# A change to a kernel

A Trainium2 kernel in raw Bass. Each change is traced through the code before it is run; then its result is given, and at the end why.

## The inputs

From the reference program:

~~~python
D_MODEL = 1024
BATCH = 1
SEQ = 512
DEPTH = 1
MIX_WIDTH = D_MODEL
ATTN_WIDTH = D_MODEL // 2
HGRN_WIDTH = MIX_WIDTH - ATTN_WIDTH
DIFF_HEADS = 4
DIFF_VDIM = ATTN_WIDTH // DIFF_HEADS
DIFF_QK = DIFF_VDIM // 2
Q_BLOCK = 128
HGRN_HEADS = 4
HGRN_DIM = HGRN_WIDTH // HGRN_HEADS
HGRN_CHUNK = 64
PEER_HEADS = 8
N_KEYS = 128
N_EXPERTS = N_KEYS * N_KEYS
PEER_TOPK = 16
PEER_QDIM = 256
PEER_QHALF = PEER_QDIM // 2
PEER_TOKEN_BLOCK = 128
N_MOD = 6
EPS = 1e-6
SPLIT_SIZES = [DIFF_HEADS * 2 * DIFF_QK, DIFF_HEADS * 2 * DIFF_QK, ATTN_WIDTH,
               HGRN_WIDTH, HGRN_WIDTH, HGRN_WIDTH, HGRN_WIDTH]
IN_COLS = sum(SPLIT_SIZES)
SPLIT_POINTS = [int(v) for v in np.cumsum(SPLIT_SIZES)[:-1]]
kernel_name = "hybrid_diffattn_hgrn2_peer_block"
_drawn_inputs = setup_inputs
def setup_inputs(seed: int = 0) -> dict:
    key = jax.random.key(seed)
    ks = jax.random.split(key, 20)
    f32 = jnp.float32
    D = D_MODEL
    nrm = lambda k, shp, s: jax.random.normal(k, shp, f32) * s
    gain = lambda k, shp: 1.0 + 0.02 * jax.random.normal(k, shp, f32)
    return {
        "x": nrm(ks[0], (BATCH, SEQ, D), 1.0),
        "c": nrm(ks[1], (BATCH, D), 1.0),
        "w_ada": nrm(ks[2], (DEPTH, D, N_MOD * D), 0.5 * D ** -0.5),
        "b_ada": nrm(ks[3], (DEPTH, N_MOD * D), 0.02),
        "g_pre_mix": gain(ks[4], (DEPTH, D)),
        "g_post_mix": gain(ks[5], (DEPTH, D)),
        "g_pre_ffn": gain(ks[6], (DEPTH, D)),
        "g_post_ffn": gain(ks[7], (DEPTH, D)),
        "w_in": nrm(ks[8], (DEPTH, D, IN_COLS), D ** -0.5),
        "lam_qk": nrm(ks[9], (DEPTH, 4, DIFF_QK), 0.1),
        "g_diff_sub": gain(ks[10], (DEPTH, DIFF_VDIM)),
        "lb_theta": nrm(ks[11], (DEPTH + 1, HGRN_WIDTH), 0.1),
        "g_hgrn_out": gain(ks[12], (DEPTH, HGRN_DIM)),
        "w_out": nrm(ks[13], (DEPTH, MIX_WIDTH, D), MIX_WIDTH ** -0.5),
        "w_pq": nrm(ks[14], (DEPTH, D, PEER_HEADS * PEER_QDIM), D ** -0.5),
        "sub_keys": nrm(ks[15], (DEPTH, PEER_HEADS, 2, N_KEYS, PEER_QHALF), PEER_QHALF ** -0.5),
        "expert_u": nrm(ks[16], (DEPTH, N_EXPERTS, D), D ** -0.5),
        "expert_v": nrm(ks[17], (DEPTH, N_EXPERTS, D), D ** -0.5),
    }
def setup_inputs(seed=0):
    import zlib
    import numpy as np
    out = dict(_drawn_inputs(seed))
    spreads = {}
    factors = {'g_post_ffn': 8.0, 'lam_qk': 3.484, 'lb_theta': 4.566, 'g_hgrn_out': 3.08}
    for name, (base, spread) in spreads.items():
        noise = np.random.default_rng([zlib.crc32(name.encode()), seed]).standard_normal(out[name].shape)
        drawn = base * np.exp(spread * noise) if base else spread * noise
        out[name] = __import__('jax').numpy.asarray(drawn.astype(out[name].dtype))
    for name, factor in factors.items():
        out[name] = (out[name] * factor).astype(out[name].dtype)
    return out
~~~

## The kernel

This version passes the check below. Parts that the changes do not touch are left out, as marked.

~~~python
from contextlib import ExitStack
import concourse.bass as bass
from concourse import mybir
F32 = mybir.dt.float32
F32R = mybir.dt.float32r
BF16 = mybir.dt.bfloat16
U32 = mybir.dt.uint32
ALU = mybir.AluOpType
ACT = mybir.ActivationFunctionType
AX_X = mybir.AxisListType.X
P = 128
D = 1024
S = 512
TT = S // P
KC = D // P
HEADS = 4
HD = 128
QK = 64
W4 = HEADS * S
PH = 8
TOPK = 16
NKEY = 128
# ... lines 23 to 27 left out
RAW = 4
SPLIT = (2, 4)
UNIT = 1024
JG = 4
GROUPS = NKEY // JG
TB = 32
NTB = S // TB
class Steps:
    def __init__(self, sem):
        self.sem = sem
        self.n = 0
    def then(self, eng, ins):
        self.n += 1
        ins.then_inc(self.sem, 1)
        eng.wait_ge(self.sem, self.n)
class LoopSteps:
    def __init__(self, sem, i, each):
        self.sem, self.i, self.each = sem, i, each
        self.n = 0
    def then(self, eng, ins):
        self.n += 1
        ins.then_inc(self.sem, 1)
        eng.wait_ge(self.sem, self.i * self.each + self.n)
    def done(self):
        assert self.n == self.each, self.n
class Memory:
    pass
def build(nc, a):
    with ExitStack() as outer:
        m = Memory()
        def sb(name, shape, dt=F32, stack=outer):
            return stack.enter_context(nc.sbuf_tensor(name, shape, dt))
        def sem(name):
            return outer.enter_context(nc.semaphore(name))
        m.sb, m.sem = sb, sem
        m.psum = [outer.enter_context(nc.psum_tensor(f"bank{i}", [P, 512], F32)) for i in range(8)]
# ... lines 64 to 66 left out
        m.ident = sb("ident", [P, P])
# ... lines 68 to 71 left out
        m.mod = sb("mod", [P, 48])
        m.bada = sb("bada", [P, 48])
        m.gains = sb("gains", [P, 4, KC])
        m.cact = sb("cact", [P, KC])
        m.scale = sb("norm_scale", [P, KC])
        m.rowg = sb("rowg", [P, 2, D])
        m.ss = sb("sumsq", [P, TT])
        m.rstd = sb("rstd", [P, TT])
        m.rows = sb("rows", [P, TT, D])
        m.unit_landed = [sem(f"unit_landed{i}") for i in range(RAW)]
        m.unit_hi = sem("unit_hi")
        m.unit_lo = sem("unit_lo")
        m.unit_used = sem("unit_used")
        m.unit_evac = sem("unit_evac")
# ... lines 86 to 89 left out
        m.actT = sb("actT", [P, 2, KC, S], F32R)
# ... lines 91 to 98 left out
        m.v_raw = sb("v_raw", [P, JG, D])
        m.early_in = sb("early_in", [P, JG, S])
        m.u_landed = sem("u_landed")
# ... lines 102 to 123 stand in the diff
            act.wait_ge(m.unit_landed[u], k * 16 + (n0 // RAW + 1) * 16)
            if not (first and n0 == 0 and u < m.split):
                act.wait_ge(m.unit_used, i + (n0 - m.split + 1 + u))
            nc.scalar.activation(hl[:, 0, u % m.split, :], raw[:, u, :], ACT.Copy).then_inc(m.unit_hi, 1)
    body(0, 0, True)
    if count > RAW:
        with act.Fori(1, count // RAW) as k:
            body(k * RAW, k, False)
def unit_lo(nc, dve, m, raw, hl, u, n):
    dve.wait_ge(m.unit_hi, n + 1)
    nc.vector.tensor_tensor(hl[:, 1, u % m.split, :], raw[:, u, :], hl[:, 0, u % m.split, :].bitcast(F32),
                            ALU.subtract).then_inc(m.unit_lo, 1)
PASSES = ((0, 0), (0, 1), (1, 0))
def column_units_pe(nc, pe, m, hl, n0, e0, count, piece_lo=None):
    def body(i, first):
        for u in range(RAW):
            pe.wait_ge(m.unit_lo, i + (n0 + 1 + u))
            if not (first and e0 == 0 and u < 2):
                pe.wait_ge(m.unit_evac, i + (e0 - 1 + u))
            bank = m.psum[u % 2]
            for kc in range(KC):
                if piece_lo is not None and first and u == 0:
                    pe.wait_ge(piece_lo, kc + 1)
                for j, (a, b) in enumerate(PASSES):
                    last = nc.tensor.matmul(bank[:], hl[:, a, u % m.split, kc * P:(kc + 1) * P],
                                            m.actT[:, b, kc, :], start=(kc == 0 and j == 0),
                                            stop=(kc == KC - 1 and j == 2))
            last.then_inc(m.unit_used, 1)
# ... lines 152 to 154 left out
def column_units_dve(nc, dve, m, raw, hl, dst, n0, e0, count):
    def body(i, last):
        for u in range(RAW):
            if not (last and u == RAW - 1):
                unit_lo(nc, dve, m, raw, hl, (u + 1) % RAW, i + (n0 + u + 1))
            dve.wait_ge(m.unit_used, i + (n0 + u + 1))
            nc.vector.tensor_copy(dst[:, bass.ds(i * S + u * S, S)], m.psum[u % 2][:]).then_inc(m.unit_evac, 1)
# ... lines 162 to 164 left out
def row_units_pe(nc, pe, m, hl, n0, e0, groups, piece_lo=None):
    def body(g, parity, first):
        for u in range(RAW):
            pe.wait_ge(m.unit_lo, g * RAW + (n0 + 1 + u))
            if piece_lo is not None and first:
                pe.wait_ge(piece_lo, 2 * u + 2)
            for t in range(TT):
                if u == 0 and not first:
                    pe.wait_ge(m.unit_evac, g * TT + (e0 - TT + t + 1))
                for c in range(2):
                    kc = 2 * u + c
                    for j, (a, b) in enumerate(PASSES):
                        last = nc.tensor.matmul(m.psum[4 + t][:], m.actT[:, a, kc, t * P:(t + 1) * P],
                                                hl[:, b, u % m.split, c * S:(c + 1) * S],
                                                start=(kc == 0 and j == 0), stop=(kc == KC - 1 and j == 2))
            last.then_inc(m.unit_used, 1)
# ... lines 181 to 187 stand in the diff
        for u in range(RAW):
            if not (g == groups - 1 and u == RAW - 1) and not (g == 0 and u + 1 < done):
                unit_lo(nc, dve, m, raw, hl, (u + 1) % RAW, g * RAW + (n0 + u + 1))
# ... lines 191 to 197 stand in the diff
ADA_SLOTS = 4
ADA_FIRST = 16 // ADA
ADA_PE = (0, 6)
ADA_DVE = [c for c in range(ADA_FIRST) if c not in ADA_PE]
ADA_POOL = 32 // ADA
def ada_pe(nc, pe, m, c):
    pe.wait_ge(m.ada_landed[c % ADA_SLOTS], 16 * (c // ADA_SLOTS + 1))
    for n in range(ADA):
        col = c * ADA + n
        for kc in range(KC):
# ... lines 208 to 216 stand in the diff
        ins = nc.vector.scalar_tensor_tensor(out, w[:, :, kc], m.cact[:, kc:kc + 1], out, ALU.mult, ALU.add)
        if kc < KC - 1:
            m.dve.then(dve, ins)
    ins.then_inc(m.ada_dved, 1)
def sum_partitions(nc, m, out, rows):
    return nc.tensor.matmul(out, rows, m.ones[:, 0:1], start=True, stop=True)
def ada_pool(nc, pool, m, acc, st, slot, landed, i):
    w = m.wada[:, slot]
    pool.wait_ge(m.ada_landed[slot], landed)
    st.then(pool, nc.gpsimd.tensor_tensor(w, w, m.cact[:].unsqueeze(1).unsqueeze(3).to_broadcast([P, ADA, KC, P]),
                                          ALU.mult))
    st.then(pool, nc.gpsimd.tensor_tensor(w[:, :, 0:4], w[:, :, 0:4], w[:, :, 4:8], ALU.add))
    st.then(pool, nc.gpsimd.tensor_tensor(w[:, :, 0:2], w[:, :, 0:2], w[:, :, 2:4], ALU.add))
    nc.gpsimd.tensor_tensor(acc[:, bass.ds(i * ADA, ADA), :], w[:, :, 0], w[:, :, 1], ALU.add
                            ).then_inc(m.ada_pooled, 1)
def norm_stats(nc, act, m, x, scratch, rows_ready, out_sem):
    for t in range(TT):
        rows_ready(act, t)
        m.act.then(act, nc.scalar.activation(scratch, x[:, t, :], ACT.Square, accum_out=m.ss[:, t:t + 1]))
    nc.scalar.activation(m.rstd[:], m.ss[:], ACT.Sqrt, bias=m.eps[:, 0:1], scale=1.0 / D).then_inc(out_sem, 1)
def norm_rows_dve(nc, dve, m, x, xn, stats, stats_n, xn_ready):
    dve.wait_ge(stats, stats_n)
# ... lines 239 to 246 stand in the diff
            if dc == 0 and xn_ready is not None:
                pe.wait_ge(xn_ready, t + 1)
# ... lines 249 to 256 stand in the diff
        modulate(nc, m, piece[:, dc % 2, :], m.psum[banks + dc % 2][:], modulated, sh, dc).then_inc(bank_free, 1)
        act.wait_ge(bank_free, dc + 1)
        nc.scalar.activation(actT[:, 0, dc, :], piece[:, dc % 2, :], ACT.Copy).then_inc(hi_ready, 1)
def modulate(nc, m, out, x, modulated, sh, dc):
# ... lines 261 to 268 stand in the diff
def stage_project(nc, a, m):
    m.keep = ExitStack()
# ... lines 271 to 276 stand in the diff
    m.ada_used, m.ada_dved, m.ada_pooled = m.sem("ada_used"), m.sem("ada_dved"), m.sem("ada_pooled")
    m.kk = m.wada[:, 2].rearrange("p a k n -> p (a k n)")
    m.restart = m.wada[:, 3].rearrange("p a k n -> p (a k n)")[:, 0:W4 // 2].bitcast(BF16)
    q = m.projT[:, 2 * W4:3 * W4]
    f = m.projT[:, 3 * W4:4 * W4]
    theta = m.small[:, 4 * QK:4 * QK + 2 * HEADS]
    with ExitStack() as own:
        x = m.rows
        m.actT = m.sb("actT1", [P, 2, KC, S], F32R, own)
        xn = m.projN[:, 0:TT * D].rearrange("p (t d) -> p t d", t=TT)
        raw = m.sb("raw1", [P, RAW, UNIT], F32, own)
# ... lines 288 to 294 stand in the diff
        small = m.sem("small_landed")
        ident_ready = m.sem("ident_ready")
        const_ready = m.sem("const_ready")
        c_ready = m.sem("c_ready")
        stats = m.sem("stats1")
        xn_ready = m.sem("xn_ready1")
        transposed = m.sem("transposed1")
        bank_free = m.sem("bank_free1")
        hi_ready = m.sem("hi_ready1")
        piece_lo = m.sem("piece_lo1")
        scale_ready = m.sem("scale_ready1")
# ... lines 306 to 312 stand in the diff
            for t in range(TT):
                sp.dma_start(x[:, t, :], a.x[t * P:(t + 1) * P, :]).then_inc(x_landed[t], 16)
                if t == 0:
                    sp.dma_start(m.cact[:], a.c).then_inc(small, 16)
                    sp.dma_start(m.bada[:], a.b_ada).then_inc(small, 16)
                    sp.dma_start(m.gains[:], a.gains).then_inc(small, 16)
            for c in range(ADA_FIRST):
# ... lines 320 to 322 left out
                elif before >= 0:
                    sp.wait_ge(m.ada_dved, ADA_DVE.index(before) + 1)
                sp.dma_start(m.wada[:, c % ADA_SLOTS], a.w_ada[c]).then_inc(m.ada_landed[c % ADA_SLOTS], 16)
            sp.dma_start(m.small[:], a.small).then_inc(small_landed, 16)
            def two_chunks(k, done):
                c = ADA_FIRST + 2 * done
                if isinstance(k, int) and k + done == 0:
                    sp.wait_ge(m.ada_used, len(ADA_PE))
                    sp.wait_ge(m.ada_dved, len(ADA_DVE))
# ... lines 332 to 343 left out
        def _(pool):
# ... lines 345 to 348 left out
            nc.gpsimd.tensor_copy(m.ident_bf[:], m.ident[:]).then_inc(ident_ready, 1)
# ... lines 350 to 353 left out
            pool.wait_ge(first_summed, 1)
            st = LoopSteps(ada_step, 0, 6)
            for i in range(2):
                ada_pool(nc, pool, m, acc, st, 2 + i, 48, i)
            st.done()
            pool.wait_ge(m.ada_pooled, 2)
# ... lines 360 to 370 stand in the diff
            act.wait_ge(small, 48)
            nc.scalar.activation(m.cact[:], m.cact[:], ACT.Silu).then_inc(c_ready, 1)
            norm_stats(nc, act, m, x, scratch[:], lambda e, t: e.wait_ge(x_landed[t], 16), stats)
            for dc in range(KC):
                act.wait_ge(transposed, dc + 1)
                nc.scalar.activation(xT[:, dc, :], m.psum[dc % 2][:], ACT.Copy).then_inc(bank_free, 1)
            for u in range(2):
                act.wait_ge(m.unit_landed[u], 16)
                nc.scalar.activation(hl[:, 0, u, :], raw[:, u, :], ACT.Copy).then_inc(m.unit_hi, 1)
            act.wait_ge(bank_free, KC)
            act.wait_ge(scale_ready, 1)
            for dc in range(KC):
                if dc >= 2:
                    act.wait_ge(piece_lo, dc - 1)
                modulate(nc, m, piece[:, dc % 2, :], xT[:, dc, :], True, 0, dc).then_inc(evened, 1)
                act.wait_ge(evened, dc + 1)
                nc.scalar.activation(m.actT[:, 0, dc, :], piece[:, dc % 2, :], ACT.Copy).then_inc(hi_ready, 1)
# ... lines 388 to 391 left out
            act.wait_ge(m.unit_evac, 16)
            nc.scalar.activation(f, f, ACT.Sigmoid).then_inc(sig_ready, 1)
            nc.scalar.activation(q, q, ACT.Silu).then_inc(sig_ready, 1)
            units_hi(nc, act, m, raw, hl, 16 + RAW, RAW)
            act.wait_ge(gate_ready, 1)
            nc.scalar.activation(f, f, ACT.Ln).then_inc(log_ready, 1)
            units_hi(nc, act, m, raw, hl, 16 + 2 * RAW, RAW)
        @block.vector
        def _(dve):
# ... lines 401 to 407 stand in the diff
            nc.vector.scalar_tensor_tensor(m.scale[:], m.mod[:, 8:16], 1.0, m.gains[:, 0, :],
                                           ALU.add, ALU.mult).then_inc(scale_ready, 1)
            split_dve(nc, dve, m.actT, piece, hi_ready, piece_lo)
            column_units_dve(nc, dve, m, raw, hl, m.projT, 0, 0, 16)
# ... lines 412 to 414 left out
            def gates_of_recurrence(g):
                V = nc.vector
                if g == 0:
                    dve.wait_ge(sig_ready, 2)
                    m.dve.then(dve, V.tensor_scalar(m.lb[:, 1, :], m.lb[:, 0, :], -1.0, 1.0, ALU.mult, ALU.add))
                    for h in range(HEADS):
                        fh = f[:, h * S:(h + 1) * S]
                        last = V.tensor_scalar(fh, fh, m.lb[:, 1, h:h + 1], m.lb[:, 0, h:h + 1], ALU.mult, ALU.add)
                    m.dve.then(dve, last)
                    dve.wait_ge(m.ada_pooled, 2)
                    V.tensor_scalar(m.kk, f, -1.0, 1.0, ALU.mult, ALU.add).then_inc(gate_ready, 1)
                elif g == 1:
                    dve.wait_ge(log_ready, 1)
# ... lines 428 to 435 stand in the diff
            pe.wait_ge(c_ready, 1)
            ada_pe(nc, pe, m, 0)
            transpose_pe(nc, pe, m, xn, 0, xn_ready, bank_free, transposed)
            def sums_of_dve(some):
                for i in some:
                    pe.wait_ge(m.ada_dved, i + 1)
                    for n in range(ADA):
                        col = ADA_DVE[i] * ADA + n
                        last = sum_partitions(nc, m, m.psum[7][:, col:col + 1], acc[:, i * ADA + n, :])
# ... lines 445 to 447 left out
            ada_pe(nc, pe, m, 6)
            sums_of_dve(range(3, len(ADA_DVE))).then_inc(first_summed, 1)
# ... lines 450 to 459 stand in the diff
OWN_REF = 3
CHUNK = P
NCH = S // CHUNK
STEPS_A = HEADS * TT
LEVEL_AT = 8
LEVEL_END = LEVEL_AT + HEADS * len(LEVELS) // 2
# ... lines 466 to 468 left out
def stage_mix(nc, a, m):
    with ExitStack() as own:
        def sb(name, shape, dt=F32):
            return m.sb(name, shape, dt, own)
        cat = m.rows
        q = m.projT[:, 2 * W4:3 * W4]
        f = m.projT[:, 3 * W4:4 * W4]
        av = m.projN[:, 0:TT * S].rearrange("p (t n) -> p t n", t=TT)
        hi = m.projN[:, TT * S:2 * TT * S].rearrange("p (t n) -> p t n", t=TT)
# ... lines 478 to 484 stand in the diff
        state = sb("state", [P, NCH - 1, HEADS * HD])
        prob = sb("prob", [P, 2, S])
# ... lines 487 to 494 left out
        Z = sb("Z", [P, 2, 2])
        rz = sb("rz", [P, 2, 2])
        ss = sb("ss2", [P, 2, TT, HEADS])
        small = m.small
        lam = small[:, 0:4 * QK]
# ... lines 500 to 505 stand in the diff
        scores = m.sem("scores")
        bias_ready = m.sem("bias_ready")
# ... lines 508 to 524 left out
        squares = m.sem("squares")
# ... lines 526 to 581 left out
        def _(act):
            A = nc.scalar.activation
# ... lines 584 to 586 left out
            for n in range(STEPS_A + 1):
                if n < STEPS_A:
# ... lines 589 to 592 left out
                    for j in range(2):
                        A(prob[:, j, 0:k], m.psum[2 * (n % 2) + j][:, 0:k], ACT.Exp, bias=nbias[:, n % 2, j:j + 1],
                          scale=QK ** -0.5, accum_out=Z[:, n % 2, j:j + 1]).then_inc(probs_ready, 1)
# ... lines 596 to 631 left out
        def _(dve):
# ... lines 633 to 650 left out
            for n in range(STEPS_A + 2):
# ... lines 652 to 672 left out
                if item is not None:
# ... lines 674 to 683 left out
                    else:
# ... lines 685 to 687 left out
                        e = E[:, SLOT_E[item], :].rearrange("p (n c) -> p n c", c=2 * h)
                        ref = bv[:, :, h - 1:h].to_broadcast([P, W4 // (2 * h), 2 * h])
                        V.tensor_tensor(e, bv, ref, ALU.subtract).then_inc(diff_ready, 1)
                if n >= 2:
                    o = n - 2
# ... lines 693 to 698 stand in the diff
                    level_copies(n)
            for n in range(NCH - 1):
                dve.wait_ge(kv_done, n + 1)
# ... lines 702 to 705 left out
                else:
# ... lines 707 to 710 left out
                    V.tensor_tensor(st, st, kv, ALU.add).then_inc(state_ready, 1)
            def inverse_norms(half):
                dve.wait_ge(roots, half + 1)
                V.reciprocal(ss[:, half], ss[:, half]).then_inc(inverses, 1)
                dve.wait_ge(inverses, half + 1)
            def sum_squares(half, t):
                dve.wait_ge(squares, half * TT + t + 1)
# ... lines 718 to 736 left out
        def _(pe):
# ... lines 738 to 740 left out
            def level_matmuls(n):
                for u in range(2 * (n - LEVEL_AT), 2 * (n - LEVEL_AT) + 2):
# ... lines 743 to 746 left out
                    for c in range(NCH):
                        at = slice(h * S + c * CHUNK, h * S + (c + 1) * CHUNK)
# ... lines 749 to 751 left out
            for n in range(STEPS_A + 2):
                if n < STEPS_A:
# ... lines 754 to 757 left out
                    for j in range(2):
                        part = slice(j * QK, (j + 1) * QK)
                        bank = m.psum[2 * (n % 2) + j]
# ... lines 761 to 764 left out
                if n >= 2:
# ... lines 766 to 768 left out
                    if o >= 1:
                        pe.wait_ge(attn_read, o)
                    for kb in range(t + 1):
# ... lines 772 to 778 stand in the diff
                    pe.wait_ge(mixed_ready, o + 1)
                    if o >= 1:
                        pe.wait_ge(mixedT_ready, o)
                    for kb in range(o % TT + 1):
                        last = T.transpose(m.psum[4][:, kb * P:(kb + 1) * P], mixed[:, o % 2, kb * P:(kb + 1) * P],
                                           m.ident[:])
# ... lines 785 to 803 left out
            for t in range(NCH):
                if t >= 1:
                    pe.wait_ge(state_ready, t)
                for h in range(HEADS):
                    at = slice(h * S + t * CHUNK, h * S + (t + 1) * CHUNK)
# ... lines 809 to 815 left out
def stage_join(nc, a, m):
    h2T = m.actT
    with ExitStack() as own:
        m.actT = m.sb("catT", [P, 2, KC, S], F32R, own)
        catT = m.actT
        raw, hl = m.raw, m.hl
        x = m.sb("x3", [P, TT, D], F32, own)
        piece = m.sb("piece3", [P, 2, S], F32, own)
        scratch = m.sb("scratch3", [P, D], F32, own)
        gcol = m.sb("gcol", [P, 2, KC], F32, own)
        diag = m.sb("diag", [P, 2 * KC, P], F32, own)
        y = m.rows[:].rearrange("p t d -> p (t d)").rearrange("p (g t n) -> p t g n", g=2, t=TT)
        sem = m.sem
        x_landed = sem("x_again_landed")
        diag_ready, row_ready = sem("diag_ready"), sem("row_ready")
        cat_tr, cat_free, cat_lo, cat_hi = sem("cat_tr"), sem("cat_free"), sem("cat_lo"), sem("cat_hi")
        stats = sem("stats3")
        x2_ready, x2_stored = sem("x2_ready"), sem("x2_stored")
        stats_b, xn_ready = sem("stats3b"), sem("xn_ready3")
        transposed, bank_free, hi_ready, piece_lo = sem("tr3"), sem("free3"), sem("hi3"), sem("lo3")
# ... lines 836 to 851 stand in the diff
            sp.wait_ge(x2_ready, TT)
            sp.dma_start(a.x2, x[:]).then_inc(x2_stored, 16)
            sp.wait_ge(x2_stored, 16)
        @block.gpsimd
        def _(pool):
            for u in range(RAW):
                pool.wait_ge(m.unit_hi, n0 + 8 + u + 1)
                nc.gpsimd.tensor_tensor(hl[:, 1, u, :], raw[:, u, :], hl[:, 0, u, :].bitcast(F32), ALU.subtract
                                        ).then_inc(m.unit_lo, 1)
        @block.scalar
        def _(act):
            A = nc.scalar.activation
            def hi(n, landed):
                u = n % RAW
# ... lines 866 to 884 stand in the diff
                act.wait_ge(m.unit_used, n0 + n - RAW + 1)
                hi(n, (rounds + n // RAW + 1) * 16)
            norm_stats(nc, act, m, x, scratch[:], lambda e, t: e.wait_ge(x2_ready, t + 1), stats_b)
            split_act(nc, act, m, h2T, 4, piece, transposed, bank_free, piece_lo, hi_ready, True, 24)
# ... lines 889 to 927 stand in the diff
    m.evacs += 8
    m.actT = h2T
# ... lines 930 to 934 left out
def candidate_sums(eng, out, first, second):
    at = 0
    for a0, a1, n in ROWS:
        c = a1 - a0
        o = out[:, :, at:at + c * n].rearrange("p h (a b) -> p h a b", a=c)
        last = eng.tensor_tensor(o, first[:, :, a0:a1].unsqueeze(3).to_broadcast([P, TT, c, n]),
# ... lines 941 to 943 left out
def stage_select(nc, a, m):
    with ExitStack() as own:
        def sb(name, shape, dt=F32):
            return m.sb(name, shape, dt, own)
        qT = sb("qT", [P, RAW, S])
        keys = sb("keys", [P, HJ * NKEY])
        raw, hl = m.raw, m.hl
# ... lines 951 to 971 left out
        sem = m.sem
        keys_landed = sem("keys_landed")
# ... lines 974 to 980 left out
        n0, e0 = m.units, m.evacs
# ... lines 982 to 984 left out
        def _(sp):
            sp.dma_start(keys[:], a.keys).then_inc(keys_landed, 16)
            units_load(nc, sp, m, a.w_pq, raw, n0, HJ, done=RAW)
            def body(i, first):
                for u in range(RAW):
                    sp.wait_ge(m.unit_lo, i + (n0 + HJ - RAW + 1 + u))
                    sp.dma_start(raw[:, u, :], a.u[bass.ds(i + u, 1), :, :].rearrange("a p f -> p (a f)")
                                 ).then_inc(m.unit_landed[u], 16)
                    if not (first and u < 2):
                        sp.wait_ge(m.unit_evac, i + (e0 + HJ + u - 1))
                        sp.dma_start(a.early[bass.ds(i + (u - 2), 1), :, :].rearrange("a p f -> p (a f)"),
                                     early[:, u % 2, :]).then_inc(early_stored[u % 2], 16)
# ... lines 997 to 1032 left out
        def _(act):
            def hi(i, k, u):
                act.wait_ge(m.unit_landed[u], k * 16 + (n0 // RAW + 1) * 16)
                act.wait_ge(m.unit_used, i + (n0 - m.split + 1 + u))
                nc.scalar.activation(hl[:, 0, u % m.split, :], raw[:, u, :], ACT.Copy).then_inc(m.unit_hi, 1)
# ... lines 1038 to 1145 left out
        def _(pe):
            def unit(i, u, first):
                pe.wait_ge(m.unit_lo, i + (n0 + 1 + u))
                if not (first and u < 2):
                    pe.wait_ge(m.unit_evac, i + (e0 - 1 + u))
                bank = m.psum[u % 2]
                for kc in range(KC):
                    for j, (x, z) in enumerate(PASSES):
                        last = nc.tensor.matmul(bank[:], hl[:, x, u % m.split, kc * P:(kc + 1) * P],
                                                m.actT[:, z, kc, :], start=(kc == 0 and j == 0),
# ... lines 1156 to 1161 stand in the diff
                for t in range(TT):
                    last = nc.tensor.matmul(m.psum[2 + u % RAW][:, t * P:(t + 1) * P],
                                            qT[:, u % RAW, t * P:(t + 1) * P],
                                            keys[:, bass.ds((i + u) * NKEY, NKEY)], start=True, stop=True)
                last.then_inc(scored, 1)
            def queries_round(i, first):
                for u in range(RAW):
# ... lines 1169 to 1175 stand in the diff
            unit(HJ, 0, False)
            score(HJ, -1, False)
            for u in range(1, RAW):
                unit(HJ, u, False)
            with pe.Fori(HJ // RAW + 1, ROUNDS) as k:
# ... lines 1181 to 1189 left out
ROUND = 8
ACT_ROWS = 2
PER = 4
CHUNKS = ROUND // PER
BUFS = 4
DROW = NKEY * S + 1024
def stage_gates(nc, a, m):
    with ExitStack() as own:
        def sb(name, shape, dt=F32):
            return m.sb(name, shape, dt, own)
# ... lines 1200 to 1208 left out
        sem = m.sem
# ... lines 1210 to 1215 left out
        rounds = 2 * TB // ROUND
# ... lines 1217 to 1219 left out
        def _(pool):
# ... lines 1221 to 1224 left out
            def body(i, first):
                for b in range(rounds):
                    pool.wait_ge(hits_ready, i * rounds + (b + 1))
                    if not (first and b < BUFS):
                        pool.wait_ge(gated, i * (rounds * CHUNKS) + (b + 1 - BUFS) * CHUNKS)
                    n = bass.ds(i * (rounds * ROUND) + b * ROUND, pool_n)
                    nc.gpsimd.tensor_tensor(
                        onehot1[:, b % BUFS, 0:pool_n, :].rearrange("p t k -> p k t"), hits[:, b % BUFS, :, 0:pool_n],
                        slotsT[:, 2, n].unsqueeze(1).to_broadcast([P, NKEY, pool_n]), ALU.mult
                        ).then_inc(pool_rows, 1)
# ... lines 1235 to 1238 left out
        def _(act):
            def scale_rows(i, b, first):
# ... lines 1241 to 1243 left out
                for u in range(pool_n, ROUND):
                    last = nc.scalar.activation(onehot1[:, b % BUFS, u, :], hits[:, b % BUFS, :, u], ACT.Copy,
                                                scale=gate[:, b % BUFS, u:u + 1])
                last.then_inc(act_rows, 1)
            def read_gates(i, b, first):
# ... lines 1249 to 1251 left out
                for c in range(CHUNKS):
                    act.wait_ge(gated, i * (rounds * CHUNKS) + (b * CHUNKS + c + 1))
                    at = (b * ROUND + c * PER) % TB
# ... lines 1255 to 1257 left out
            def body(i, first):
                for b in range(rounds):
                    scale_rows(i, b, first)
                    if b >= 1:
                        read_gates(i, b - 1, first)
                    elif not first:
                        read_gates(i - 1, rounds - 1, False)
# ... lines 1265 to 1269 left out
        def _(sp):
# ... lines 1271 to 1275 left out
            with sp.Fori(0, pairs) as p:
                for k in range(2):
                    sp.wait_ge(gates_read, p * (2 * TB // PER) + ((k + 1) * (TB // PER)))
                    dst = a.gates[:, 0:NKEY * S].rearrange("p (g n) -> p g n", n=NTB * JG * TB)
# ... lines 1280 to 1284 left out
        def _(dve):
# ... lines 1286 to 1288 left out
            def body(i, first):
                for b in range(rounds):
                    if not (first and b < BUFS):
                        dve.wait_ge(gated, i * (rounds * CHUNKS) + (b + 1 - BUFS) * CHUNKS)
                    n = bass.ds(i * (rounds * ROUND) + b * ROUND, ROUND)
                    V.tensor_copy(gate[:, b % BUFS, :], slotsT[:, 2, n])
                    V.tensor_tensor(hits[:, b % BUFS], iota_bf[:],
                                    first_bf[:, n].unsqueeze(1).to_broadcast([P, NKEY, ROUND]), ALU.is_equal
                                    ).then_inc(hits_ready, 1)
                    V.tensor_tensor(onehot2[:, b % BUFS], iota[:].unsqueeze(1).to_broadcast([P, ROUND, NKEY]),
                                    slotsT[:, 1, n].unsqueeze(2).to_broadcast([P, ROUND, NKEY]), ALU.is_equal
                                    ).then_inc(second_ready, 1)
# ... lines 1301 to 1304 left out
        def _(pe):
            def body(i, first):
                for b in range(rounds):
                    pe.wait_ge(pool_rows, i * rounds + (b + 1))
                    pe.wait_ge(second_ready, i * rounds + (b + 1))
                    for c in range(CHUNKS):
                        if not (first and b < BUFS):
                            pe.wait_ge(gates_read, i * (rounds * CHUNKS) + ((b - BUFS) * CHUNKS + c + 1))
                        if c == pool_n // PER:
                            pe.wait_ge(act_rows, i * rounds + (b + 1))
                        for k in range(PER):
                            u = c * PER + k
                            last = nc.tensor.matmul(m.psum[CHUNKS * (b % BUFS) + c][:, k * NKEY:(k + 1) * NKEY],
                                                    onehot1[:, b % BUFS, u, :], onehot2[:, b % BUFS, u, :],
                                                    start=True, stop=True)
                        last.then_inc(gated, 1)
# ... lines 1321 to 1323 left out
def stage_experts(nc, a, m):
    with ExitStack() as own:
        def sb(name, shape, dt=F32):
            return m.sb(name, shape, dt, own)
# ... lines 1328 to 1335 left out
        sem = m.sem
# ... lines 1337 to 1343 left out
        squares, stats, out_ready = sem("squares5"), sem("stats5"), sem("out_ready")
# ... lines 1345 to 1391 left out
        def _(act):
# ... lines 1393 to 1424 left out
            for t in range(TT):
                m.act.then(act, nc.scalar.activation(v_raw[:, t, :], y[:, t, :], ACT.Square,
                                                     accum_out=m.ss[:, t:t + 1]))
            nc.scalar.activation(m.rstd[:], m.ss[:], ACT.Sqrt, bias=m.eps[:, 0:1], scale=1.0 / D).then_inc(stats, 1)
        @block.vector
        def _(dve):
# ... lines 1431 to 1455 left out
            def add(g):
# ... lines 1457 to 1483 left out
        def _(pe):
# ... lines 1485 to 1501 left out
            with pe.Fori(PRE, GROUPS) as g:
# ... lines 1503 to 1512 left out
                def piece(p, j):
# ... lines 1514 to 1531 left out
def kernel(**inputs):
# ... lines 1533 to 1540 left out
    def rows(w):
# ... lines 1542 to 1546 left out
    parts = [w_in[:, i * S:(i + 1) * S] for i in range(7)]
# ... lines 1548 to 1573 left out
    a.gates = nc.dram_tensor("expert_gates", (P, DROW), F32).ap()
# ... lines 1575 to 1578 left out
~~~

## The check

Each version is built for the chip and then run in the instruction-level simulator with its race detector on. The run must end, and the outputs must be finite and agree with the reference within bounds. A version can fail by a data race, a semaphore race, a deadlock, NaN or inf, wrong values, a read of memory that it has not written, or a refusal by the build. The simulator fills memory that was never written with NaN and refuses most reads of bytes that still belong to an earlier tile. The race detector takes semaphore waits and drains, with what follows from them, as order. Queue order serves between TensorE's matmuls and transposes, except in the row-tile case below; on another engine it does not order a compute instruction's write after an earlier compute instruction's read, whatever the distance. It also counts as data races, when nothing orders them, two engines on one PSUM bank and 32-partition quadrant, reads included; two matmuls from different row tiles of one tiling mode into one bank and quadrant; and two Pool instructions in which different Q7 cores both read or both write the same 16 partitions, the cores being counted from each operand's start partition. A wait on an engine's compute instruction covers its earlier compute instructions. Most reads of SBUF or PSUM bytes last written under another tensor's name are refused, padding included.

## Change 1, to the kernel above

~~~diff
--- before.py
+++ after.py
@@ -102,22 +102,22 @@
         m.early_landed = [sem(f"early_landed{j}") for j in range(JG)]
         stage_gates(nc, a, m)
         stage_experts(nc, a, m)
-def units_load(nc, sp, m, src, raw, n0, count, between=None, done=0):
-    def body(i, k, first):
+def units_load(nc, sp, m, src, raw, n0, count, after=None, done=0):
+    def body(i, first):
         for u in range(RAW):
-            if between and u == 2 and not (first and n0 == 0):
-                between(k)
             if first and u < done:
                 continue
             if not (first and n0 == 0):
                 sp.wait_ge(m.unit_lo, i + (n0 - RAW + 1 + u))
             sp.dma_start(raw[:, u, :], src[bass.ds(i + u, 1), :, :].rearrange("a p f -> p (a f)")
                          ).then_inc(m.unit_landed[u], 16)
-    body(0, 0, True)
-    if between and n0 == 0:
-        between(0)
+    body(0, True)
+    if after:
+        after(0)
     with sp.Fori(1, count // RAW) as k:
-        body(k * RAW, k, False)
+        body(k * RAW, False)
+        if after:
+            after(k)
 def units_hi(nc, act, m, raw, hl, n0, count, done=0):
     def body(i, k, first):
         for u in range(done if first else 0, RAW):
@@ -181,7 +181,7 @@
     body(0, 0, True)
     with pe.Fori(1, groups) as g:
         body(g, 0, False)
-def row_units_dve(nc, dve, m, raw, hl, dst, n0, e0, groups, after=None, done=0):
+def row_units_dve(nc, dve, m, raw, hl, dst, n0, e0, groups, after=None, done=0, evac=None):
     if not done:
         unit_lo(nc, dve, m, raw, hl, 0, n0)
     for g in range(groups):
@@ -191,7 +191,10 @@
         dve.wait_ge(m.unit_used, g * RAW + (n0 + RAW))
         for t in range(TT):
             at = g * TT * S + t * S
-            nc.vector.tensor_copy(dst[:, at:at + S], m.psum[4 + t][:]).then_inc(m.unit_evac, 1)
+            if evac:
+                evac(g, t, m.psum[4 + t][:]).then_inc(m.unit_evac, 1)
+            else:
+                nc.vector.tensor_copy(dst[:, at:at + S], m.psum[4 + t][:]).then_inc(m.unit_evac, 1)
         if after:
             after(g)
 ADA = 2
@@ -208,9 +211,9 @@
             last = nc.tensor.matmul(m.psum[7][:, col:col + 1], m.wada[:, c % ADA_SLOTS, n, kc, :],
                                     m.cact[:, kc:kc + 1], start=(kc == 0), stop=(kc == KC - 1))
     last.then_inc(m.ada_used, 1)
-def ada_dve(nc, dve, m, acc, c, i):
-    w = m.wada[:, c % ADA_SLOTS]
-    dve.wait_ge(m.ada_landed[c % ADA_SLOTS], 16 * (c // ADA_SLOTS + 1))
+def ada_dve(nc, dve, m, acc, slot, landed, i):
+    w = m.wada[:, slot]
+    dve.wait_ge(m.ada_landed[slot], landed)
     out = acc[:, i * ADA:(i + 1) * ADA, :]
     m.dve.then(dve, nc.vector.tensor_scalar(out, w[:, :, 0], m.cact[:, 0:1], None, ALU.mult))
     for kc in range(1, KC):
@@ -239,8 +242,10 @@
     m.dve.then(dve, nc.vector.reciprocal(m.rstd[:], m.rstd[:]))
     for t in range(TT):
         nc.vector.tensor_scalar(xn[:, t, :], x[:, t, :], m.rstd[:, t:t + 1], None, ALU.mult).then_inc(xn_ready, 1)
-def transpose_pe(nc, pe, m, xn, banks, xn_ready, bank_free, transposed):
+def transpose_pe(nc, pe, m, xn, banks, xn_ready, bank_free, transposed, between=None):
     for dc in range(KC):
+        if between and 2 <= dc < 6:
+            between(dc - 2)
         if dc >= 2:
             pe.wait_ge(bank_free, dc - 1)
         for t in range(TT):
@@ -249,8 +254,10 @@
             last = nc.tensor.transpose(m.psum[banks + dc % 2][:, t * P:(t + 1) * P],
                                        xn[:, t, dc * P:(dc + 1) * P], m.ident[:])
         last.then_inc(transposed, 1)
-def split_act(nc, act, m, actT, banks, piece, transposed, bank_free, piece_lo, hi_ready, modulated, sh):
+def split_act(nc, act, m, actT, banks, piece, transposed, bank_free, piece_lo, hi_ready, modulated, sh, between=None):
     for dc in range(KC):
+        if between and dc == 2:
+            between()
         act.wait_ge(transposed, dc + 1)
         if dc >= 2:
             act.wait_ge(piece_lo, dc - 1)
@@ -261,8 +268,10 @@
     if not modulated:
         return nc.scalar.activation(out, x, ACT.Copy)
     return nc.scalar.activation(out, x, ACT.Identity, scale=m.scale[:, dc:dc + 1], bias=m.mod[:, sh + dc:sh + dc + 1])
-def split_dve(nc, dve, actT, piece, hi_ready, piece_lo):
+def split_dve(nc, dve, actT, piece, hi_ready, piece_lo, between=None):
     for dc in range(KC):
+        if between and dc == 2:
+            between()
         dve.wait_ge(hi_ready, dc + 1)
         nc.vector.tensor_tensor(actT[:, 1, dc, :], piece[:, dc % 2, :], actT[:, 0, dc, :].bitcast(F32),
                                 ALU.subtract).then_inc(piece_lo, 1)
@@ -271,6 +280,7 @@
     m.projT = m.sb("projT", [P, 4 * W4], F32, m.keep)
     m.projN = m.sb("projN", [P, 3 * TT * S], F32, m.keep)
     m.wada = m.sb("wada", [P, ADA_SLOTS, ADA, KC, P], F32, m.keep)
+    m.acc = m.sb("ada_sums", [P, 32, P], F32, m.keep)
     m.small = m.sb("small2", [P, 2 * 2 * QK + 2 * HEADS + 2 * HD], F32, m.keep)
     m.lb = m.sb("lb", [P, 2, HEADS], F32, m.keep)
     m.ada_landed = [m.sem(f"ada_landed{i}") for i in range(ADA_SLOTS)]
@@ -288,7 +298,7 @@
         hl = m.sb("hl1", [P, 2, SPLIT[0], UNIT], F32R, own)
         m.split = SPLIT[0]
         piece = m.sb("piece1", [P, 2, S], F32, own)
-        acc = m.sb("ada_sums", [P, 32, P], F32, own)
+        acc = m.acc
         scratch = acc[:, 32 - KC:].rearrange("p a n -> p (a n)")
         xT = m.projT[:, 0:KC * S].rearrange("p (k s) -> p k s", k=KC)
         x_landed = [m.sem(f"x_tile{t}_landed") for t in range(TT)]
@@ -306,7 +316,7 @@
         evened = m.sem("transposed_read1")
         small_landed, theta_diff, sig_ready = m.sem("small_landed2"), m.sem("theta_diff"), m.sem("sig_ready")
         gate_ready, log_ready, restart_ready = m.sem("gate_ready"), m.sem("log_ready"), m.sem("restart_ready")
-        ada_step, ada_summed, first_summed = m.sem("ada_step"), m.sem("ada_summed"), m.sem("first_summed")
+        ada_step, first_summed = m.sem("ada_step"), m.sem("first_summed")
         block = own.enter_context(nc.Block())
         @block.sync
         def _(sp):
@@ -360,11 +370,13 @@
             m.pool.then(pool, nc.gpsimd.memset(m.restart, 1.0))
             nc.gpsimd.memset(m.restart.rearrange("p (n c) -> p n c", c=CHUNK)[:, :, 0:1], 0.0
                              ).then_inc(restart_ready, 1)
-            with pool.Fori(1, ADA_POOL // 2) as k:
+            last = ADA_POOL // 2 - 1
+            with pool.Fori(1, last) as k:
                 st = LoopSteps(ada_step, k, 6)
                 for i in range(2):
                     ada_pool(nc, pool, m, acc, st, i, k * 16 + 32, k * 2 + i)
                 st.done()
+            ada_pool(nc, pool, m, acc, LoopSteps(ada_step, last, 3), 0, last * 16 + 32, last * 2)
         @block.scalar
         def _(act):
             act.wait_ge(const_ready, 3)
@@ -401,7 +413,7 @@
             norm_rows_dve(nc, dve, m, x, xn, stats, 1, xn_ready)
             dve.wait_ge(c_ready, 1)
             for i, c in enumerate(ADA_DVE):
-                ada_dve(nc, dve, m, acc, c, i)
+                ada_dve(nc, dve, m, acc, c % ADA_SLOTS, 16 * (c // ADA_SLOTS + 1), i)
             unit_lo(nc, dve, m, raw, hl, 0, 0)
             dve.wait_ge(first_summed, 1)
             m.dve.then(dve, nc.vector.tensor_tensor(m.mod[:, 0:16], m.psum[7][:, 0:16], m.bada[:, 0:16], ALU.add))
@@ -428,8 +440,8 @@
                     dve.wait_ge(restart_ready, 1)
                     m.dve.then(dve, V.tensor_tensor_scan(f, m.restart, f, 0.0, ALU.mult, ALU.add))
             row_units_dve(nc, dve, m, raw, hl, m.projN, 16, 16, 3, gates_of_recurrence)
-            dve.wait_ge(ada_summed, 1)
-            nc.vector.tensor_tensor(m.mod[:, 16:48], m.psum[3][:, 0:32], m.bada[:, 16:48], ALU.add)
+            ada_dve(nc, dve, m, acc, 1, (ADA_POOL // 2 + 1) * 16, ADA_POOL - 1)
+            dve.wait_ge(m.ada_dved, len(ADA_DVE) + 1)
         @block.tensor
         def _(pe):
             pe.wait_ge(ident_ready, 1)
@@ -450,10 +462,6 @@
             pe.wait_ge(bank_free, KC)
             column_units_pe(nc, pe, m, hl, 0, 0, 16, piece_lo)
             row_units_pe(nc, pe, m, hl, 16, 16, 3)
-            pe.wait_ge(m.ada_pooled, ADA_POOL)
-            for n in range(32):
-                last = sum_partitions(nc, m, m.psum[3][:, n:n + 1], acc[:, n, :])
-            last.then_inc(ada_summed, 1)
     m.units, m.evacs = 28, 28
 LEVELS = ("own", 8, 16, 32, 64)
 OWN = 8
@@ -478,7 +486,7 @@
         hg = m.projN[:, 2 * TT * S:3 * TT * S]
         kk = m.kk
         b = f
-        E = sb("E", [P, 2, W4])
+        E = m.wada[:, 0:2].rearrange("p s a k n -> p s (a k n)")
         F = sb("F", [P, 4, W4])
         attnT = sb("attnT", [P, HEADS, S])
         kbT = sb("kbT", [P, NCH - 1, HEADS * HD])
@@ -500,6 +508,7 @@
         g_diff = small[:, 4 * QK + 2 * HEADS:4 * QK + 2 * HEADS + HD]
         g_hgrn = small[:, 4 * QK + 2 * HEADS + HD:]
         masks_ready = m.sem("masks_ready")
+        mod_summed, mod_read = m.sem("mod_summed"), m.sem("mod_read")
         hg_ready = m.sem("hg_ready")
         lam_sums = m.sem("lam_sums")
         lam_exps = m.sem("lam_exps")
@@ -693,6 +702,10 @@
                     h, t = divmod(o, TT)
                     dve.wait_ge(attn_out, o + 1)
                     V.tensor_copy(cat[:, t, h * HD:(h + 1) * HD], m.psum[5][:, 0:HD]).then_inc(attn_read, 1)
+                if n == LEVEL_AT - 1:
+                    dve.wait_ge(mod_summed, LEVEL_AT)
+                    V.tensor_tensor(m.mod[:, 16:48], m.psum[7][:, 0:32], m.bada[:, 16:48], ALU.add
+                                    ).then_inc(mod_read, 1)
                 if n == LEVEL_AT:
                     dve.wait_ge(masks_ready, 2)
                 if LEVEL_AT <= n < LEVEL_END:
@@ -772,7 +785,13 @@
                         last = T.matmul(m.psum[5][:, 0:HD], mixedT[:, o % 2, kb * P:(kb + 1) * P],
                                         av[:, kb, h * HD:(h + 1) * HD], start=(kb == 0), stop=(kb == t))
                     last.then_inc(attn_out, 1)
+                if n < LEVEL_AT:
+                    for c in range(n * 32 // LEVEL_AT, (n + 1) * 32 // LEVEL_AT):
+                        last = sum_partitions(nc, m, m.psum[7][:, c:c + 1], m.acc[:, c, :])
+                    last.then_inc(mod_summed, 1)
                 if LEVEL_AT <= n < LEVEL_END:
+                    if n == LEVEL_AT:
+                        pe.wait_ge(mod_read, 1)
                     level_matmuls(n)
                 if 1 <= n <= STEPS_A:
                     o = n - 1
@@ -836,16 +855,13 @@
         squared, parts_added = sem("squared3"), sem("parts_added")
         parts = m.sb("sumsq_parts", [P, 2, TT], F32, own)
         n0, e0 = m.units, m.evacs
-        def diagonals(g):
-            if g == 0:
-                for c in range(2 * KC):
-                    nc.vector.tensor_scalar(diag[:, c, :], m.ident[:], gcol[:, c // KC, c % KC:c % KC + 1], None,
-                                            ALU.mult).then_inc(diag_ready, 1)
         block = own.enter_context(nc.Block())
         @block.sync
         def _(sp):
-            sp.dma_start(x[:], a.x.rearrange("(t p) d -> p t d", p=P)).then_inc(x_landed, 16)
-            units_load(nc, sp, m, a.w_out, raw, n0, 8)
+            def residual(k):
+                if isinstance(k, int):
+                    sp.dma_start(x[:], a.x.rearrange("(t p) d -> p t d", p=P)).then_inc(x_landed, 16)
+            units_load(nc, sp, m, a.w_out, raw, n0, 8, residual)
             for u in range(RAW):
                 sp.wait_ge(m.unit_lo, n0 + 8 - RAW + 1 + u)
                 sp.dma_start(raw[:, u, :], a.w_pq[u]).then_inc(m.unit_landed[u], 16)
@@ -866,19 +882,23 @@
                 act.wait_ge(m.unit_landed[u], landed)
                 A(hl[:, 0, u, :], raw[:, u, :], ACT.Copy).then_inc(m.unit_hi, 1)
             rounds = n0 // RAW
-            for n in range(2):
-                hi(n, (rounds + 1) * 16)
-            split_act(nc, act, m, catT, 4, piece, cat_tr, cat_free, cat_lo, cat_hi, False, 0)
+            def first_hi():
+                for n in range(2):
+                    hi(n, (rounds + 1) * 16)
+            split_act(nc, act, m, catT, 4, piece, cat_tr, cat_free, cat_lo, cat_hi, False, 0, first_hi)
+            def squares(g):
+                act.wait_ge(m.unit_used, n0 + (g + 1) * RAW)
+                for t in range(TT):
+                    A(scratch[:, (t % 2) * S:(t % 2 + 1) * S], m.psum[4 + t][:], ACT.Square,
+                      accum_out=parts[:, g, t:t + 1]).then_inc(squared, 1)
+                    act.wait_ge(squared, g * TT + t + 1)
             for n in range(2, 8):
+                if n == 7:
+                    squares(0)
                 if n >= RAW:
                     act.wait_ge(m.unit_used, n0 + n - RAW + 1)
                 hi(n, (rounds + n // RAW + 1) * 16)
-            for g in range(2):
-                for t in range(TT):
-                    act.wait_ge(m.unit_evac, e0 + g * TT + t + 1)
-                    A(scratch[:, (t % 2) * S:(t % 2 + 1) * S], y[:, t, g], ACT.Square, accum_out=parts[:, g, t:t + 1]
-                      ).then_inc(squared, 1)
-                    act.wait_ge(squared, g * TT + t + 1)
+            squares(1)
             act.wait_ge(parts_added, 1)
             A(m.rstd[:], m.ss[:], ACT.Sqrt, bias=m.eps[:, 0:1], scale=1.0 / D).then_inc(stats, 1)
             for n in range(8, 8 + RAW):
@@ -889,39 +909,44 @@
         @block.vector
         def _(dve):
             V = nc.vector
-            for u in range(2):
-                unit_lo(nc, dve, m, raw, hl, u, n0 + u)
-            split_dve(nc, dve, catT, piece, cat_hi, cat_lo)
             for w, (gate, gain) in enumerate(((16, 1), (40, 3))):
                 m.dve.then(dve, V.tensor_tensor(gcol[:, w, :], m.mod[:, gate:gate + KC], m.gains[:, gain, :],
                                                 ALU.mult))
-            m.dve.then(dve, V.scalar_tensor_tensor(m.scale[:], m.mod[:, 32:40], 1.0, m.gains[:, 2, :],
-                                                   ALU.add, ALU.mult))
-            row_units_dve(nc, dve, m, raw, hl, m.rows[:].rearrange("p t d -> p (t d)"), n0, e0, 2, diagonals, 2)
-            dve.wait_ge(squared, 2 * TT)
-            V.tensor_tensor(m.ss[:], parts[:, 0], parts[:, 1], ALU.add).then_inc(parts_added, 1)
+            for c in range(2 * KC):
+                V.tensor_scalar(diag[:, c, :], m.ident[:], gcol[:, c // KC, c % KC:c % KC + 1], None, ALU.mult
+                                ).then_inc(diag_ready, 1)
+            def first_lo():
+                for u in range(2):
+                    unit_lo(nc, dve, m, raw, hl, u, n0 + u)
+            split_dve(nc, dve, catT, piece, cat_hi, cat_lo, first_lo)
             for c in range(4):
                 dve.wait_ge(row_ready, c + 1)
                 m.dve.then(dve, V.tensor_copy(m.rowg[:, c // 2, (c % 2) * S:(c % 2 + 1) * S], m.psum[c][:]))
+            m.dve.then(dve, V.scalar_tensor_tensor(m.scale[:], m.mod[:, 32:40], 1.0, m.gains[:, 2, :],
+                                                   ALU.add, ALU.mult))
+            def times_gain(g, t, bank):
+                dve.wait_ge(squared, g * TT + t + 1)
+                return V.tensor_tensor(y[:, t, g], bank, m.rowg[:, 0, g * S:(g + 1) * S], ALU.mult)
+            row_units_dve(nc, dve, m, raw, hl, None, n0, e0, 2, None, 2, times_gain)
+            V.tensor_tensor(m.ss[:], parts[:, 0], parts[:, 1], ALU.add).then_inc(parts_added, 1)
             dve.wait_ge(stats, 1)
             dve.wait_ge(x_landed, 16)
             m.dve.then(dve, V.reciprocal(m.rstd[:], m.rstd[:]))
+            dve.wait_ge(m.unit_evac, e0 + 2 * TT)
             for t in range(TT):
-                g = m.rowg[:, 0, :].rearrange("p (g n) -> p g n", g=2)
                 xt = x[:, t, :].rearrange("p (g n) -> p g n", g=2)
-                m.dve.then(dve, V.scalar_tensor_tensor(y[:, t], y[:, t], m.rstd[:, t:t + 1], g, ALU.mult, ALU.mult))
-                V.tensor_tensor(xt, xt, y[:, t], ALU.add).then_inc(x2_ready, 1)
+                V.scalar_tensor_tensor(xt, y[:, t], m.rstd[:, t:t + 1], xt, ALU.mult, ALU.add).then_inc(x2_ready, 1)
             norm_rows_dve(nc, dve, m, x, m.rows, stats_b, 1, xn_ready)
             split_dve(nc, dve, h2T, piece, hi_ready, piece_lo)
         @block.tensor
         def _(pe):
-            transpose_pe(nc, pe, m, m.rows, 4, None, cat_free, cat_tr)
-            pe.wait_ge(cat_free, KC)
-            row_units_pe(nc, pe, m, hl, n0, e0, 2, cat_lo)
-            for c in range(4):
+            def gain_row(c):
                 pe.wait_ge(diag_ready, 4 * c + 4)
                 nc.tensor.matmul(m.psum[c][:], m.ones[:], diag[:, 4 * c:4 * c + 4, :].rearrange("p c n -> p (c n)"),
                                  start=True, stop=True).then_inc(row_ready, 1)
+            transpose_pe(nc, pe, m, m.rows, 4, None, cat_free, cat_tr, gain_row)
+            pe.wait_ge(cat_free, KC)
+            row_units_pe(nc, pe, m, hl, n0, e0, 2, cat_lo)
             pe.wait_ge(m.unit_evac, e0 + 2 * TT)
             transpose_pe(nc, pe, m, m.rows, 4, xn_ready, bank_free, transposed)
     m.units += 8
@@ -1156,6 +1181,8 @@
                                                 stop=(kc == KC - 1 and j == 2))
                 last.then_inc(m.unit_used, 1)
             def score(i, u, first):
+                if first:
+                    pe.wait_ge(keys_landed, 16)
                 pe.wait_ge(m.unit_evac, i + (e0 + 1 + u))
                 if not first:
                     pe.wait_ge(scores_read, i + (u + 1 - RAW))
@@ -1169,7 +1196,6 @@
                     unit(i, u, first)
                     if not (first and u < 1):
                         score(i, u - 1, first)
-            pe.wait_ge(keys_landed, 16)
             queries_round(0, True)
             with pe.Fori(1, HJ // RAW) as k:
                 queries_round(k * RAW, False)
~~~

### Trace

1. The hunks, in order:
- `units_load`: `between` becomes `after`, called after each round.
- `row_units_dve`: optional `evac` on banks 4 to 7.
- `ada_dve`: takes `slot` and `landed` directly.
- `transpose_pe`, `split_act`, `split_dve`: optional `between`.
- `stage_project`: `m.acc` moves to `m.keep`. `ada_summed` is dropped.
- Pool: loop is `Fori(1, last)` plus one trailing `ada_pool` with `LoopSteps(ada_step, last, 3)`.
- DVE: takes the last chunk (slot 1, acc 30:32). PE column sums leave this stage.
- `stage_mix`: `E` aliases `m.wada[:, 0:2]`. Column sums run in bank 7 with `mod_summed` and `mod_read`.
- `stage_join`: residual load later, diagonals and gain rows earlier, squares taken from PSUM, gain applied in evacuation.
- `stage_select`: the `keys_landed` wait moves into `score`.

2. `units_load`. `after(0)` runs after round 0, then `after(k)` in the loop. In the join, `residual` acts only for an int, so `x_landed` receives 16 once, as `dve.wait_ge(x_landed, 16)` needs. In select, `done=RAW` with no `after` leaves the same loads. The project caller lies partly in left-out lines, and its `two_chunks` is seen only in part.

3. Chunk accounting in the projection. With `ADA = 2`, `ADA_FIRST = 8` and `ADA_POOL = 16`. The first eight chunks land each slot twice, value 32. The Pool's first two chunks use slots 2 and 3 at 48. Loop trip k uses slots 0 and 1 at `k * 16 + 32`: 48 for k=1, 96 for k=4. Now `last = 7`, the loop covers k=1..6, and the tail takes slot 0 at 7*16+32 = 144, chunk 14. DVE takes slot 1 at `(ADA_POOL // 2 + 1) * 16` = 144, chunk 15, acc 30:32. Chunks, slots and landing counts agree.

4. Do the tail's step counts agree too? `ada_pool` calls `st.then` three times, and each wait is `self.i * self.each + self.n`.
- Before the loop: `LoopSteps(ada_step, 0, 6)`, two calls, waits 1 to 6.
- k=1: waits 7 to 12. k=3: 19 to 24. k=6: 37 to 42.
- `ada_step` therefore stands at 42 when the loop ends. The `k * 6` form shows that the count is never reset.
- Tail: `LoopSteps(ada_step, last, 3)` gives 7*3+n, so 22, 23 and 24. The tail's own increments make 43, 44 and 45.

All three tail waits were met during trip k=3. They hold nothing.

5. What do those waits have to order? The Pool instructions are:
- A: `tensor_tensor(w, w, m.cact..., ALU.mult)`, reads and writes all of wada slot 0.
- B: `w[:, :, 0:4] + w[:, :, 4:8]` into `w[:, :, 0:4]`.
- C: `w[:, :, 0:2] + w[:, :, 2:4]` into `w[:, :, 0:2]`.
- The last add reads `w[:, :, 0]` and `w[:, :, 1]` into acc.

B reads A's output and overwrites bytes that A reads. C does the same to B. A wait for 22 is ordered only after an increment from trip 3, not after A. `pool.wait_ge(m.ada_landed[slot], landed)` stands before A and nothing else stands between them. The instructions share partitions, so each Q7 core touches only its own rows. Yet the check does not let queue order on Pool place a write after an earlier read, whatever the distance. The pair A to B, and then B to C, is unordered on every schedule: a data race in wada slot 0.

6. Could this be a semaphore race or a hang instead? All `ada_step` increments come from Pool, and that engine has already observed 42 before it waits for 22. No rival increment decides the wait, and it never blocks. The data conflict is what remains.

7. DVE's extra `ada_dve`. It waits for slot 1 at 144. Each accumulating step uses `m.dve.then`, and the last one increments `ada_dved` to 7, which `len(ADA_DVE) + 1` = 7 awaits. acc 30:32 was ACT's `scratch`; ACT's squares precede `stats`, which DVE awaited in `norm_rows_dve`. This closes.

8. `E` is 2 x 2048 fp32, and two wada slots hold 2 x (2*8*128) = 2 x 2048. `V.tensor_tensor(e, bv, ref, ...)` writes it under the wada name. `m.kk` and `m.restart` are slots 2 and 3, so they are not overlapped. Closed on shape and name.

9. Bank 7 in the mix. Steps n=0..7 each sum four columns, 32 in all. DVE at n=7 waits for `mod_summed` 8, which PE increments in its own step 7. PE waits for `mod_read` at n=8 before `level_matmuls`. The sums are single matmuls with start and stop, so clearing the bank's written-bits loses no partial sum. Earlier bank-7 uses stand in `stage_project`, as in `ada_pe` and `sums_of_dve`.

10. Join, start-up order. DVE builds 16 diagonals first. PE at dc=2..5 waits for 4, 8, 12 and 16 of them and writes banks 0 to 3, while transposes use 4 and 5. ACT does two pieces and then `first_hi`; DVE does two and then `first_lo`. Neither waits in reverse: piece 2 follows both.

11. Join, squares. ACT's `squares(0)` waits for `unit_used` n0+4. DVE produces lo 4 before its own group-0 wait, from ACT's n=4, which needs only n0+1. ACT then reads bank 4+t and increments `squared`; `times_gain` waits for g*4+t+1 before it reads that bank, so ACT and DVE do not meet on it. For g=1, ACT waits for n0+8, and PE rewrites each bank only after its `unit_evac`. The last evacuation awaits `squared` 8, so the `parts` addition is ordered. `dve.wait_ge(m.unit_evac, e0 + 2 * TT)` orders the y reads.

12. Select. Scores with `first` true are u=1..3 of round 0, each waiting for `keys_landed`, and later scores follow on the same PE queue. Closed.

13. Weighing. The join and mix changes close where printed. The tail of the Pool work does not: waits 22 to 24 against a count of 42 leave dependent in-place Pool operations unordered on every schedule. It is also met earliest, in `stage_project`. The values might still come out right in the simulator, but the race detector is expected to stop on wada slot 0.

Verdict before the run: it fails with a data race (chance of passing: 4 in 100).

### Result

The version failed with a data race.

~~~text
RaceCondition: Single-core race (core 0)
READ(wada) without proper synchronization with prior op WRITE(wada) which is Pool instruction #70, but this READ is only synchronized with Pool instructions through #69.
Prior Instruction I-319 :  PL TensorTensor wait:S[ada_landed0]>=144 out=[dt.float32@wada_set:[[8192, 128], [1, 2048]]] in=[dt.float32@wada_set:[[8192, 128], [1, 2048]], dt.float32@cact_set:[[8, 128], [0, 2], [1, 8], [0, 128]]] op=AluOpType.mult  update:S[ada_step]++1
Current Instruction I-321 :  PL TensorTensor wait:S[ada_step]>=22 out=[dt.float32@wada_set:[[8192, 128], [1024, 2], [1, 512]]] in=[dt.float32@wada_set:[[8192, 128], [1024, 2], [1, 512]], dt.float32@wada_set+512:[[8192, 128], [1024, 2], [1, 512]]] op=AluOpType.add  update:S[ada_step]++1
~~~

## Trying a fix

Steps 4 and 5 found this fault: I-321 waits for `ada_step` 22, already met in the loop, while I-319, Pool instruction #70, writes `wada` slot 0. The tail's per-trip size must stay the loop's 6, so its waits become 43, 44 and 45.

~~~diff
--- before.py
+++ after.py
@@ -377,5 +377,5 @@
                     ada_pool(nc, pool, m, acc, st, i, k * 16 + 32, k * 2 + i)
                 st.done()
-            ada_pool(nc, pool, m, acc, LoopSteps(ada_step, last, 3), 0, last * 16 + 32, last * 2)
+            ada_pool(nc, pool, m, acc, LoopSteps(ada_step, last, 6), 0, last * 16 + 32, last * 2)
         @block.scalar
         def _(act):
~~~

With `last` 7 the base becomes 42, the count after the loop, so each tail wait needs the increment just issued. The three increments reach 45, so no wait hangs; `done()` is not called on this object, so its half trip passes. The final add into acc 28:30 has no wait in this stage and leans on the block's end, as the old last write of `m.mod` did. Faults in left-out lines of later stages remain the risk. Chance of passing: 88 in 100.

The patched version failed with a data race.

~~~text
RaceCondition: Single-core race (core 0)
WRITE(x3) without proper synchronization with prior op WRITE(x3) that updates x_again_landed to 16, but this WRITE only waited on x_again_landed >= 0. Both are SDMA packets (numbered per (queue, engine) ring, over the whole run, in the order their producers registered them): prior is packets on HWDGE queue of SP (qSPDynamicHW) engines 0,1,2,3,4,5,6,7,8,9,10,11,12,13,14,15 (#64 on engine 0); current is packets on HWDGE queue of SP (qSPDynamicHW) engines 0,1,2,3,4,5,6,7,8,9,10,11,12,13,14,15 (#69 on engine 0): same ring (engine 0), but no packet from #64 up to (not including) #69 carries DMB or  [cut]
[cut]
~~~

### A second try, on top of the first

The run shows the first fault gone: no `wada` race is reported, and another fault that it hid now shows in the join. The message, cut near its end, names two SP DMA writes of `x3` on one ring, #64 and then #69, the later having waited only for `x_again_landed` >= 0. Only `residual` writes `x` by DMA. `units_load` calls `after(0)`, then `after(k)` in `Fori(1, count // RAW)`; count 8 over `RAW` 4 makes that one trip, k = 1. The second write shows that this k also passes `isinstance(k, int)`, contrary to step 2. The load is issued twice, with no wait on `x_landed` between, and `dve.wait_ge(x_landed, 16)` would cover only one. The repair must limit the load to round 0, as `two_chunks` does by testing `k + done == 0`. `units_load` rightly calls after each round.

~~~diff
--- before.py
+++ after.py
@@ -860,5 +860,5 @@
         def _(sp):
             def residual(k):
-                if isinstance(k, int):
+                if isinstance(k, int) and k == 0:
                     sp.dma_start(x[:], a.x.rearrange("(t p) d -> p t d", p=P)).then_inc(x_landed, 16)
             units_load(nc, sp, m, a.w_out, raw, n0, 8, residual)
~~~

Round 0 passes k = 0 and issues the load; the single trip passes 1 and issues nothing. `x_again_landed` then ends at 16, exactly what DVE awaits before it adds into x, so the second write and its unordered landing are gone. The test on the type stays in front, so a register value is never compared. The remaining risk is a later fault in the join's new squares and gain order or in `stage_select`, which traced clean. Chance of passing: 88 in 100.

The patched version passed the check.

The run confirms both mends in the simulator; the patched version was not run on a chip. Both faults are cured: the waits follow their producers and the load is issued once, so nothing of the change is given up. One reading is wrong: `dve.wait_ge(x_landed, 16)` "would cover only one". With two loads on one semaphore, 16 may mix their increments and cover neither fully. No further place to mend shows in the printed lines.

## Why change 1 failed

The first rule comes from the message: a Pool read of bytes that an earlier Pool instruction wrote needs a wait or a drain that covers that writer; a wait on a later Pool compute instruction covers it too. Before the change the loop ran to `ADA_POOL // 2` with 6 increments a trip, so every wait matched its own increment.

The second rule is of DMAs: within one ring a write after an earlier write is not ordered, so two loads into the same bytes on SP's queue need a wait that covers the first one's completion. Before the change the load was a plain statement before `units_load`, issued once.

On a chip, harm from the first fault is unclear. Both operands start at partition 0, so each Q7 core reads only its own partitions, while the Trainium skill's GPSIMD page reports stale reads for partitions of a different core. The second fault leaves `x` open to a late landing over the sums that DVE adds in place.

The trace in hindsight. The verdict was right: step 4 decided it, and step 5 named the pair that the first message reports. Step 5 leaned on the checker's write-after-read rule; the reported pair is a read after a write, which the step also named.

Step 2 is false in what it says of `residual`. It took for granted, without a printed line, that the single trip of `Fori(1, 2)` hands `after` something other than an int. The second run showed two loads, so `x_landed` would receive 32, not 16 once. Step 13's claim that the join closes where printed falls with it, and step 11 never asked how often x is loaded.

The patched version ran to the end, so the remaining join, mix and select closures met the check there. Step 2 touched left-out lines.

To carry over. When a trip is peeled off a loop whose semaphore waits are index times increments per trip, recompute the peeled waits from the real running count: where the peeled part keeps the loop's index, the multiplier must stay the loop's own increments per trip, even if the peeled part issues fewer. When a callback must act once, test the round's number, not only the type of its index: a one-trip loop may pass an int.
